# Rework of the expert pipeline's engine order, hi/lo split assignment and token-transpose handoff, with a DVE reorder in attention

A Trainium2 kernel in raw Bass, reviewed for correctness before it was run.

## The reference

~~~python
import jax, jax.numpy as jnp
from jax import lax
import numpy as np
D_MODEL = 1024
BATCH = 1
SEQ = 512
DEPTH = 2
CONV_WIDTH = 3
HEAD_DIM = 64
N_HEADS = D_MODEL // HEAD_DIM
N_KV_GROUPS = 4
HEADS_PER_GROUP = N_HEADS // N_KV_GROUPS
N_BRANCH = 3
N_KV_SLOTS = 2 * N_BRANCH
CMP_BLOCK = 32
CMP_STRIDE = 16
CMP_HIDDEN = 256
SLC_BLOCK = 64
N_SELECT = 16
WINDOW = 512
Q_BLOCK = 128
FORCE_BONUS = 1000.0
ROPE_THETA = 10000.0
N_GROUPS = 4
EXPERTS_PER_GROUP = 8
N_EXPERTS = N_GROUPS * EXPERTS_PER_GROUP
TOP_K_INNER = 2
D_EXPERT = D_MODEL // 2
DISPATCH_ROWS = 256
RMS_EPS = 1e-6
kernel_name = 'hybrid_shortconv_nsa_hmoe'
def rmsnorm(x, g):
    xf = x.astype(jnp.float32)
    y = xf * lax.rsqrt(jnp.mean(xf * xf, axis=-1, keepdims=True) + RMS_EPS)
    return (y * g.astype(jnp.float32)).astype(x.dtype)
def rope(t, positions):
    half = HEAD_DIM // 2
    inv = ROPE_THETA ** (-jnp.arange(half, dtype=jnp.float32) / half)
    ang = positions.astype(jnp.float32)[..., None] * inv
    cos = jnp.cos(ang)[:, :, None, :]
    sin = jnp.sin(ang)[:, :, None, :]
    t1 = t[..., :half].astype(jnp.float32)
    t2 = t[..., half:].astype(jnp.float32)
    return jnp.concatenate([t1 * cos - t2 * sin, t2 * cos + t1 * sin], axis=-1).astype(t.dtype)
def masked_softmax(s, mask):
    s = jnp.where(mask, s.astype(jnp.float32), -jnp.inf)
    m = jnp.max(s, axis=-1, keepdims=True)
    m = jnp.where(jnp.isfinite(m), m, 0.0)
    e = jnp.exp(s - m)
    d = jnp.sum(e, axis=-1, keepdims=True)
    return e / jnp.maximum(d, jnp.float32(1e-30))
def short_conv_mixer(h, w_in, conv_w, w_out):
    d = h.shape[-1]
    proj = h @ w_in
    b_gate, c_gate, v = jnp.split(proj, 3, axis=-1)
    u = c_gate * v
    y = lax.conv_general_dilated(
        u, conv_w.astype(u.dtype)[:, None, :], window_strides=(1,),
        padding=[(CONV_WIDTH - 1, 0)], dimension_numbers=('NWC', 'WIO', 'NWC'),
        feature_group_count=d)
    return (b_gate * y) @ w_out
def nsa_shared_kv(h, positions, w_kv, cmp_pos_k, cmp_w1_k, cmp_w2_k, cmp_pos_v, cmp_w1_v, cmp_w2_v):
    b, s, _ = h.shape
    kv = (h @ w_kv).reshape(b, s, N_KV_SLOTS, N_KV_GROUPS, HEAD_DIM)
    k_c, v_c, k_s, v_s, k_w, v_w = [kv[:, :, i] for i in range(N_KV_SLOTS)]
    k_s = rope(k_s, positions)
    k_w = rope(k_w, positions)
    n_cmp = (s - CMP_BLOCK) // CMP_STRIDE + 1
    idx = jnp.arange(n_cmp)[:, None] * CMP_STRIDE + jnp.arange(CMP_BLOCK)[None, :]
    def compress(t, pos, w1, w2):
        blk = t[:, idx] + pos[None, None, :, None, :]
        blk = blk.transpose(0, 1, 3, 2, 4).reshape(b, n_cmp, N_KV_GROUPS, CMP_BLOCK * HEAD_DIM)
        return jax.nn.gelu(blk @ w1) @ w2
    k_cmp = compress(k_c, cmp_pos_k, cmp_w1_k, cmp_w2_k)
    v_cmp = compress(v_c, cmp_pos_v, cmp_w1_v, cmp_w2_v)
    n_slc = s // SLC_BLOCK
    k_slc = k_s.reshape(b, n_slc, SLC_BLOCK, N_KV_GROUPS, HEAD_DIM).transpose(0, 3, 1, 2, 4)
    v_slc = v_s.reshape(b, n_slc, SLC_BLOCK, N_KV_GROUPS, HEAD_DIM).transpose(0, 3, 1, 2, 4)
    pad = ((0, 0), (WINDOW, 0), (0, 0), (0, 0))
    k_win = jnp.pad(k_w, pad)
    v_win = jnp.pad(v_w, pad)
    return k_cmp, v_cmp, k_slc, v_slc, k_win, v_win
def selection_map(n_cmp, n_slc):
    c0 = jnp.arange(n_cmp) * CMP_STRIDE
    j0 = jnp.arange(n_slc) * SLC_BLOCK
    ov = jnp.minimum(c0[:, None] + CMP_BLOCK, j0[None, :] + SLC_BLOCK) - jnp.maximum(c0[:, None], j0[None, :])
    return jnp.clip(ov, 0).astype(jnp.float32) / CMP_BLOCK
def nsa_attention(h, positions, w_in, w_out, k_cmp, v_cmp, k_slc, v_slc, k_win, v_win):
    b, s, _ = h.shape
    dtype = h.dtype
    qd = N_HEADS * HEAD_DIM
    proj = h @ w_in
    q = proj[..., :qd].reshape(b, s, N_HEADS, HEAD_DIM)
    gates = jax.nn.sigmoid(proj[..., qd:].astype(jnp.float32)).reshape(
        b, s, N_KV_GROUPS, HEADS_PER_GROUP, N_BRANCH)
    scale = HEAD_DIM ** -0.5
    q_rot = (rope(q, positions) * scale).reshape(b, s, N_KV_GROUPS, HEADS_PER_GROUP, HEAD_DIM)
    q_cmp = (q * scale).reshape(b, s, N_KV_GROUPS, HEADS_PER_GROUP, HEAD_DIM)
    n_cmp = k_cmp.shape[1]
    n_slc = k_slc.shape[2]
    n_sel = min(N_SELECT, n_slc)
    cmp_end = jnp.arange(n_cmp) * CMP_STRIDE + CMP_BLOCK - 1
    slc_map = selection_map(n_cmp, n_slc)
    blk_ids = jnp.arange(n_slc)
    bi = jnp.arange(b)[:, None, None, None]
    gi = jnp.arange(N_KV_GROUPS)[None, None, :, None]
    def one_block(i):
        qs = i * Q_BLOCK
        t = qs + jnp.arange(Q_BLOCK)
        qc = lax.dynamic_slice_in_dim(q_cmp, qs, Q_BLOCK, axis=1)
        qr = lax.dynamic_slice_in_dim(q_rot, qs, Q_BLOCK, axis=1)
        gt = lax.dynamic_slice_in_dim(gates, qs, Q_BLOCK, axis=1)
        s_c = jnp.einsum('bqghd,bcgd->bqghc', qc, k_cmp)
        m_c = (cmp_end[None, :] <= t[:, None])[None, :, None, None, :]
        p_c = masked_softmax(s_c, m_c)
        o_c = jnp.einsum('bqghc,bcgd->bqghd', p_c.astype(dtype), v_cmp)
        imp = jnp.einsum('bqghc,cj->bqgj', p_c, slc_map)
        cur = t // SLC_BLOCK
        valid = blk_ids[None, :] * SLC_BLOCK <= t[:, None]
        forced = (blk_ids[None, :] == 0) | (blk_ids[None, :] == cur[:, None]) | (blk_ids[None, :] == cur[:, None] - 1)
        score = jnp.where(valid[None, :, None, :],
                          imp + jnp.where(forced, FORCE_BONUS, 0.0)[None, :, None, :], -1.0)
        _, sel = lax.top_k(score, n_sel)
        k_g = k_slc[bi, gi, sel]
        v_g = v_slc[bi, gi, sel]
        kpos = sel[..., None] * SLC_BLOCK + jnp.arange(SLC_BLOCK)
        s_s = jnp.einsum('bqghd,bqgnkd->bqghnk', qr, k_g).reshape(
            b, Q_BLOCK, N_KV_GROUPS, HEADS_PER_GROUP, n_sel * SLC_BLOCK)
        m_s = (kpos <= t[None, :, None, None, None]).reshape(b, Q_BLOCK, N_KV_GROUPS, 1, n_sel * SLC_BLOCK)
        p_s = masked_softmax(s_s, m_s).reshape(b, Q_BLOCK, N_KV_GROUPS, HEADS_PER_GROUP, n_sel, SLC_BLOCK)
        o_s = jnp.einsum('bqghnk,bqgnkd->bqghd', p_s.astype(dtype), v_g)
        kw = lax.dynamic_slice_in_dim(k_win, qs, Q_BLOCK + WINDOW, axis=1)
        vw = lax.dynamic_slice_in_dim(v_win, qs, Q_BLOCK + WINDOW, axis=1)
        wpos = qs - WINDOW + jnp.arange(Q_BLOCK + WINDOW)
        diff = t[:, None] - wpos[None, :]
        m_w = ((diff >= 0) & (diff < WINDOW) & (wpos[None, :] >= 0))[None, :, None, None, :]
        s_w = jnp.einsum('bqghd,bkgd->bqghk', qr, kw)
        p_w = masked_softmax(s_w, m_w)
        o_w = jnp.einsum('bqghk,bkgd->bqghd', p_w.astype(dtype), vw)
        o = (gt[..., 0:1] * o_c.astype(jnp.float32) + gt[..., 1:2] * o_s.astype(jnp.float32)
             + gt[..., 2:3] * o_w.astype(jnp.float32))
        return o.astype(dtype).reshape(b, Q_BLOCK, qd)
    out = lax.map(one_block, jnp.arange(s // Q_BLOCK))
    out = out.transpose(1, 0, 2, 3).reshape(b, s, qd)
    return out @ w_out
def hier_moe(h, w_rg, b_rg, w_re, b_re, w_gate, w_up, w_down):
    b, s, d = h.shape
    n_tok = b * s
    xf = h.reshape(n_tok, d)
    g_logits = (xf @ w_rg).astype(jnp.float32) + b_rg.astype(jnp.float32)
    g_prob = jax.nn.softmax(g_logits, axis=-1)
    g_top = jnp.argmax(g_logits, axis=-1)
    p_g = jnp.take_along_axis(g_prob, g_top[:, None], axis=1)[:, 0]
    e_logits = ((xf @ w_re).astype(jnp.float32) + b_re.astype(jnp.float32)).reshape(
        n_tok, N_GROUPS, EXPERTS_PER_GROUP)
    chosen = jnp.take_along_axis(e_logits, g_top[:, None, None], axis=1)[:, 0]
    top_vals, top_idx = lax.top_k(chosen, TOP_K_INNER)
    weights = p_g[:, None] * jax.nn.softmax(top_vals, axis=-1)
    expert = g_top[:, None] * EXPERTS_PER_GROUP + top_idx
    a_exp = expert.reshape(-1)
    a_tok = jnp.repeat(jnp.arange(n_tok), TOP_K_INNER)
    a_w = weights.reshape(-1)
    n_asg = n_tok * TOP_K_INNER
    onehot = jax.nn.one_hot(a_exp, N_EXPERTS, dtype=jnp.int32)
    rank = jnp.take_along_axis(jnp.cumsum(onehot, axis=0), a_exp[:, None], axis=1)[:, 0] - 1
    counts = jnp.sum(onehot, axis=0)
    padded = (counts + DISPATCH_ROWS - 1) // DISPATCH_ROWS * DISPATCH_ROWS
    pend = jnp.cumsum(padded)
    pstart = pend - padded
    dest = pstart[a_exp] + rank
    n_chunks = -(-n_asg // DISPATCH_ROWS) + N_EXPERTS
    n_rows = n_chunks * DISPATCH_ROWS
    row_tok = jnp.zeros((n_rows,), jnp.int32).at[dest].set(a_tok)
    row_w = jnp.zeros((n_rows,), jnp.float32).at[dest].set(a_w)
    chunk_exp = jnp.clip(jnp.searchsorted(pend, jnp.arange(n_chunks) * DISPATCH_ROWS, side='right'),
                         0, N_EXPERTS - 1)
    xs = xf[row_tok].reshape(n_chunks, DISPATCH_ROWS, d)
    def run_chunk(args):
        xc, e = args
        return (jax.nn.silu(xc @ w_gate[e]) * (xc @ w_up[e])) @ w_down[e]
    ys = lax.map(run_chunk, (xs, chunk_exp)).reshape(n_rows, d)
    out = jax.ops.segment_sum(ys * row_w[:, None].astype(ys.dtype), row_tok, num_segments=n_tok)
    return out.reshape(b, s, d).astype(h.dtype)
def setup_inputs(seed: int = 0) -> dict:
    key = jax.random.key(seed)
    ks = iter(jax.random.split(key, 32))
    f32 = jnp.float32
    def nrm(shape, scale):
        return jax.random.normal(next(ks), shape, f32) * scale
    d = D_MODEL
    n_a = DEPTH // 2
    n_b = DEPTH - n_a
    gd = N_KV_GROUPS * HEAD_DIM
    qd = N_HEADS * HEAD_DIM
    cin = CMP_BLOCK * HEAD_DIM
    return {
        'x': nrm((BATCH, SEQ, d), 1.0),
        'positions': jnp.tile(jnp.arange(SEQ, dtype=jnp.int32)[None, :], (BATCH, 1)),
        'norm_mix': 1.0 + nrm((DEPTH, d), 0.02),
        'norm_ffn': 1.0 + nrm((DEPTH, d), 0.02),
        'conv_w_in': nrm((n_a, d, 3 * d), d ** -0.5),
        'conv_w': nrm((n_a, CONV_WIDTH, d), CONV_WIDTH ** -0.5),
        'conv_w_out': nrm((n_a, d, d), d ** -0.5),
        'norm_kv': 1.0 + nrm((d,), 0.02),
        'w_kv': nrm((d, N_KV_SLOTS * gd), d ** -0.5),
        'cmp_pos_k': nrm((CMP_BLOCK, HEAD_DIM), 0.1),
        'cmp_w1_k': nrm((cin, CMP_HIDDEN), cin ** -0.5),
        'cmp_w2_k': nrm((CMP_HIDDEN, HEAD_DIM), CMP_HIDDEN ** -0.5),
        'cmp_pos_v': nrm((CMP_BLOCK, HEAD_DIM), 0.1),
        'cmp_w1_v': nrm((cin, CMP_HIDDEN), cin ** -0.5),
        'cmp_w2_v': nrm((CMP_HIDDEN, HEAD_DIM), CMP_HIDDEN ** -0.5),
        'attn_w_in': nrm((n_b, d, qd + N_BRANCH * N_HEADS), d ** -0.5),
        'attn_w_out': nrm((n_b, qd, d), qd ** -0.5),
        'router_group_w': nrm((DEPTH, d, N_GROUPS), d ** -0.5),
        'router_group_b': nrm((DEPTH, N_GROUPS), 0.01),
        'router_expert_w': nrm((DEPTH, d, N_EXPERTS), d ** -0.5),
        'router_expert_b': nrm((DEPTH, N_EXPERTS), 0.01),
        'expert_w_gate': nrm((DEPTH, N_EXPERTS, d, D_EXPERT), d ** -0.5),
        'expert_w_up': nrm((DEPTH, N_EXPERTS, d, D_EXPERT), d ** -0.5),
        'expert_w_down': nrm((DEPTH, N_EXPERTS, D_EXPERT, d), D_EXPERT ** -0.5),
        'norm_final': 1.0 + nrm((d,), 0.02),
    }
def reference(x, positions, norm_mix, norm_ffn, conv_w_in, conv_w, conv_w_out, norm_kv, w_kv,
              cmp_pos_k, cmp_w1_k, cmp_w2_k, cmp_pos_v, cmp_w1_v, cmp_w2_v, attn_w_in, attn_w_out,
              router_group_w, router_group_b, router_expert_w, router_expert_b,
              expert_w_gate, expert_w_up, expert_w_down, norm_final):
    n_a = DEPTH // 2
    shared = None
    for l in range(DEPTH):
        if l < n_a:
            h = rmsnorm(x, norm_mix[l])
            x = x + short_conv_mixer(h, conv_w_in[l], conv_w[l], conv_w_out[l])
        else:
            if shared is None:
                shared = nsa_shared_kv(rmsnorm(x, norm_kv), positions, w_kv, cmp_pos_k, cmp_w1_k, cmp_w2_k,
                                       cmp_pos_v, cmp_w1_v, cmp_w2_v)
            h = rmsnorm(x, norm_mix[l])
            x = x + nsa_attention(h, positions, attn_w_in[l - n_a], attn_w_out[l - n_a], *shared)
        x = x + hier_moe(rmsnorm(x, norm_ffn[l]), router_group_w[l], router_group_b[l],
                         router_expert_w[l], router_expert_b[l],
                         expert_w_gate[l], expert_w_up[l], expert_w_down[l])
    return rmsnorm(x, norm_final)
_drawn_inputs = setup_inputs
def setup_inputs(seed=0):
    import zlib
    import numpy as np
    out = dict(_drawn_inputs(seed))
    spreads = {}
    factors = {'norm_kv': 6.137,
     'cmp_pos_k': 6.974,
     'router_group_b': 24.514,
     'norm_final': 8.478,
     'cmp_pos_v': 6.065}
    for name, (base, spread) in spreads.items():
        noise = np.random.default_rng([zlib.crc32(name.encode()), seed]).standard_normal(out[name].shape)
        drawn = base * np.exp(spread * noise) if base else spread * noise
        out[name] = __import__('jax').numpy.asarray(drawn.astype(out[name].dtype))
    for name, factor in factors.items():
        out[name] = (out[name] * factor).astype(out[name].dtype)
    return out
~~~

## The kernel before

This version failed with a data race:

~~~text
PsumBankConflict: PSUM bank conflict (core 0): DVE READ(ps0) and the earlier Activation READ(ps0) both use PSUM bank 0, partitions 0-31, and nothing orders them: the earlier instruction is Activation instruction #34 and engine DVE is only synchronized with Activation instructions through #33. Two engines may not access one 2048-byte PSUM bank within the same 32-partition quadrant at the same time, reads included and whether or not their bytes overlap (here partitions 0-127 on Activation and 0-127 on DVE): the bank is one single-ported RAM per partition and the hardware does not arbitrate. On trn2 the NEFF runs to completion and NRT reports TRAINIUM_NC_ERROR_TYPE_PSUM_COLLISION (NRT_EXEC_COMPLETED_WITH_ERR, code 1004), a colliding read can return corrupted data and a colliding Activation or DVE write is mostly dropped; measured for every pairing of a PE write, an Activation read or write and a DVE read or write in one block, clean across quadrants and across banks. Order the two with a semaphore wait, or put them on different banks. (neuron-cc's scheduler fences such pairs, in a pass concourse does not run; Tile serializes the accesses to each PSUM bank.)
Prior Instruction I-1142 : ACT Activation wait:S[e0_x_transposed]>=1 out=[dt.float32r@e0_xst_set+1024:[[2048, 128], [128, 4], [1, 64]]] in=[dt.float32@ps0_set+64:[[512, 128], [128, 4], [1, 64]], 0, 1, 0] func=ActivationFunctionType.Copy  update:S[e0_x_hi]++1
[cut]
~~~

Parts that the change does not touch are left out, as marked.

~~~python
from contextlib import ExitStack
import concourse.bass as bass
from concourse import mybir
ALU = mybir.AluOpType
ACT = mybir.ActivationFunctionType
AX = mybir.AxisListType
F32 = mybir.dt.float32
F32R = mybir.dt.float32r
BF16 = mybir.dt.bfloat16
I32 = mybir.dt.int32
U32 = mybir.dt.uint32
P = 128
S = 512
D = 1024
NT = S // P
NK = D // P
EPS = 1e-6
NEG = -1e30
HD = 64
NH = 16
NG = 4
HPG = NH // NG
NBR = 3
CMP = 32
STRIDE = 16
NCMP = (S - CMP) // STRIDE + 1
NBLK = 32
HID = 256
NJ = CMP // 2
SCALE = HD ** -0.5
MAGIC = 12582912.0
PI = 3.141592653589793
PI32 = 3.1415925
TWO_PI = (6.28125, 0.0019354820251464844, -1.7484556025237907e-07)
G = 4
EPG = 8
E = G * EPG
F = D // 2
KF = F // P
C = 64
N_OVF = 2 * S // C
ROWS = (E + N_OVF) * C
NPIECE = 6
PIECE = 2048
# ... lines 45 to 53 left out
def program(nc, a, out):
    with ExitStack() as ctx:
        m = Mem()
        m.a, m.out = a, out
        def sb(name, shape, dt=F32):
            return ctx.enter_context(nc.sbuf_tensor(name, shape, dt))
        def sem(name):
            return ctx.enter_context(nc.semaphore(name))
        m.stage_sems = []
        def stage_sem(name):
            m.stage_sems.append(nc.alloc_semaphore(name=name))
# ... lines 65 to 79 left out
        m.ps = [ctx.enter_context(nc.psum_tensor(f"ps{i}", [P, 512], F32)) for i in range(8)]
        m.slots_y = nc.dram_tensor("slots_y", (ROWS, D), F32, kind="Internal").ap()
# ... lines 82 to 94 left out
def moe(nc, m, L):
    with ExitStack() as ctx:
        w = Weights(nc, m, L, ctx)
        m.xn = ctx.enter_context(nc.sbuf_tensor(f"m{L}_xn", [P, NT, D], F32))
        m.slot = ctx.enter_context(nc.sbuf_tensor(f"m{L}_slot", [P, NT, 2], F32))
# ... lines 100 to 178 left out
def conv_mixer(nc, m):
    a = m.a
    CW = 256
    NCH = D // CW
    with ExitStack() as ctx:
        def sb(name, shape, dt=F32):
            return ctx.enter_context(nc.sbuf_tensor(name, shape, dt))
# ... lines 186 to 207 left out
        def _(sp):
# ... lines 209 to 220 left out
            for rows in blank:
                sp.dma_start(rows, zero[:]).then_inc(s_blank, 16)
            sp.wait_ge(s_blank, 16 * len(blank))
        @block.scalar
        def _(act):
# ... lines 226 to 305 left out
def router(nc, m, L, w):
    a = m.a
    with ExitStack() as ctx:
        def sb(name, shape, dt=F32):
            return ctx.enter_context(nc.sbuf_tensor(f"r{L}_{name}", shape, dt))
        def sem(name):
            return m.sem(f"r{L}_{name}")
        NL = G + E
# ... lines 314 to 440 left out
            own.step(dve.tensor_reduce(c1[4][:], t4[1][:], AX.X, ALU.add))
            dve.wait_ge(s_e, 2)
            own.step(dve.tensor_scalar(c1[5][:], c1[3][:], 1.0, None, ALU.add))
            own.step(dve.tensor_tensor(c1[4][:], c1[4][:], c1[5][:], ALU.mult))
            own.step(dve.reciprocal(m.wts[:, :, 0], c1[4][:]))
            own.step(dve.tensor_tensor(m.wts[:, :, 1], m.wts[:, :, 0], c1[3][:], ALU.mult))
            own.step(dve.tensor_tensor(tab[:], inc[0:1, :].unsqueeze(1).broadcast_to([1, N_OVF, E]),
                                       m.iota[0:1, 0:N_OVF].unsqueeze(2).broadcast_to([1, N_OVF, E]), ALU.is_le))
            own.step(dve.memset(tabf[:, 0:1], float(E - 1)))
            own.step(dve.tensor_reduce(tabf[:, 1:], tab[:], AX.X, ALU.add))
            own.step(dve.tensor_scalar(tabf[:], tabf[:], float(E - 1), None, ALU.min))
            own.step(dve.tensor_copy(m.ovf_e[:], tabf[:]))
            own.step(dve.tensor_copy(m.novf[:], inc[0:1, E - 1:E]))
        @block.gpsimd
        def _(pool):
            w.split_first(pool, "pool")
def may_wait(eng, s, v):
    if not isinstance(v, int) or v > 0:
        eng.wait_ge(s, v)
GATE, DOWN, UP = (0, 1), (2, 3), (4, 5)
HI = ("act", "act", "dve", "act", "dve", "act")
LO = ("dve", "dve", "dve", "pool", "dve", "dve")
class Weights:
    def __init__(self, nc, m, L, ctx):
        self.m, self.L, self.parts = m, L, {}
        self.s_hi = {"act": m.sem(f"w{L}_hi_act"), "dve": m.sem(f"w{L}_hi_dve")}
        self.s_lo = {"dve": m.sem(f"w{L}_lo_dve"), "pool": m.sem(f"w{L}_lo_pool")}
        self.s_used = m.sem(f"w{L}_used")
        self.make_room(nc, ctx, "gate_up", GATE + UP)
    def make_room(self, nc, ctx, name, pieces):
        hi, lo = (ctx.enter_context(nc.sbuf_tensor(f"w{self.L}_{name}_{part}", [P, len(pieces), PIECE], F32R))
                  for part in ("hi", "lo"))
        for n, k in enumerate(pieces):
            self.parts[k] = (hi[:, n, :], lo[:, n, :])
    def made(self, eng, table, c, k, last=False):
        who, first_step = table[k], isinstance(c, int) and c == 0
        down = sum(table[q] == who for q in DOWN)
        before = [q for q in range(k) if not (last and q in GATE) and not (first_step and q in DOWN)]
        first = 0 if first_step else c * table.count(who) - down
        may_wait(eng, (self.s_hi if table is HI else self.s_lo)[who],
                 first + sum(table[q] == who for q in before) + 1)
    def used(self, eng, c, k, last=False):
        if isinstance(c, int) and c < 0 or isinstance(c, int) and c == 0 and k in DOWN:
            return
        if isinstance(c, int) and c == 0:
            eng.wait_ge(self.s_used, {0: 1, 1: 2, 4: 3, 5: 4}[k])
        else:
            eng.wait_ge(self.s_used, c * NPIECE - 2 + k + 1 - (2 if last else 0))
    def split(self, eng, who, c, k, last=False):
        raw, (hi, lo) = self.m.raw[:, k, :], self.parts[k]
        if HI[k] == who:
            may_wait(eng, self.m.load[self.L][k], (c if k in DOWN else c + 1) * 16)
            self.used(eng, c - 1, k)
            h = eng.activation(hi, raw, ACT.Copy) if who == "act" else eng.tensor_copy(hi, raw)
            h.then_inc(self.s_hi[who], 1)
        if LO[k] == who:
            self.made(eng, HI, c, k, last)
            self.used(eng, c - 1, k)
            eng.tensor_tensor(lo, raw, hi.bitcast(F32), ALU.subtract).then_inc(self.s_lo[who], 1)
    def load(self, sp, c, k, q, e):
        self.made(sp, LO, c - 1, k)
        sp.dma_start(self.m.raw[:, k, :], piece_src(self.m, self.L, q, e)).then_inc(self.m.load[self.L][k], 16)
    def split_first(self, eng, who):
        for k in GATE + UP:
            self.split(eng, who, 0, k)
    def load_second(self, sp):
        for k, q in zip(GATE + UP, range(4)):
            self.load(sp, 1, k, q, 1)
def experts(nc, m, L, w):
    with ExitStack() as ctx:
        def sb(name, shape, dt=F32):
            return ctx.enter_context(nc.sbuf_tensor(f"e{L}_{name}", shape, dt))
        def sem(name):
            return m.sem(f"e{L}_{name}")
        H = 2 * C
        FH = F // 2
        pick = sb("pick", [P, NT, H])
        second = sb("second", [P, NT, H])
        xst = sb("xst", [P, 2, NK, H], F32R)
        w.make_room(nc, ctx, "down", DOWN)
        part = sb("part", [P, 2, FH])
        gate = sb("gate", [P, FH])
# ... lines 523 to 528 left out
        s_st, s_eq, s_pick, s_moved = sem("y_out"), sem("slot_equal"), sem("picked"), sem("slot_moved")
        s_xt, s_xhi, s_xlo = sem("x_transposed"), sem("x_hi"), sem("x_lo")
        s_used = w.s_used
        s_part = [sem("gate_part"), sem("up_part")]
# ... lines 533 to 536 left out
        ps_x, ps_gu, ps_h, ps_y = m.ps[0:2], m.ps[2:4], m.ps[4], m.ps[5:7]
        wait, made, used = may_wait, w.made, w.used
        def pe_rows(pe, i, half):
            wait(pe, s_pick, i + 1)
            wait(pe, s_xlo, i * 2)
            for k in range(4 * half, 4 * half + 4):
                for t in range(NT):
                    mm = pe.matmul(ps_x[k // 4][:, (k % 4) * P:(k % 4 + 1) * P], m.xn[:, t, k::NK], pick[:, t, :],
                                   start=(t == 0), stop=(t == NT - 1))
            if half:
                mm.then_inc(s_xt, 1)
        def pe_gate_up(pe, c, u, i, pieces):
            wait(pe, s_xlo, c + 1)
            for b, k in enumerate(pieces):
                made(pe, LO, c, k)
                if b == 0:
                    wait(pe, s_sum[i], c)
                for kk in range(4):
                    for part in range(2):
                        mm = pe.matmul(ps_gu[i][:], xst[:, u, 4 * b + kk, :], w.parts[k][part][:, kk * F:(kk + 1) * F],
                                       start=(b == 0 and kk == 0 and part == 0),
                                       stop=(b == 1 and kk == 3 and part == 1))
                mm.then_inc(s_used, 1)
        def pe_down(pe, c, last=False):
            wait(pe, s_h, c)
            wait(pe, s_hlo, c - 1)
            for k in range(2):
                mm = pe.transpose(ps_h[:, k * P:(k + 1) * P], hid[:, k::2], m.ident[:])
            mm.then_inc(s_ht, 1)
            wait(pe, s_hlo, c)
            wait(pe, s_y, c - 1)
            for h, k in enumerate(DOWN):
                made(pe, LO, c, k, last)
                for kk in range(2):
                    for part in range(2):
                        for n in range(2):
                            mm = pe.matmul(ps_y[n][:], hst[:, kk, h, :],
                                           w.parts[k][part][:, kk * D + n * 512:kk * D + (n + 1) * 512],
                                           start=(h == 0 and kk == 0 and part == 0),
                                           stop=(h == 1 and kk == 1 and part == 1))
                mm.then_inc(s_used, 1)
        def pe_step(pe, c, u):
            start = isinstance(c, int) and c == 0
            if start:
                pe_rows(pe, 0, 0)
                pe_rows(pe, 0, 1)
            pe_gate_up(pe, c, u, 0, GATE)
            if u == 1:
                pe_rows(pe, (c + 1) // 2 if isinstance(c, int) else (c + 1) >> 1, 1)
            if not start:
                pe_down(pe, c)
            if u == 0:
                pe_rows(pe, 1 if start else (c >> 1) + 1, 0)
            pe_gate_up(pe, c, u, 1, UP)
        def act_hi(act, c, k, last=False):
            if HI[k] == "act":
                w.split(act, "act", c, k, last)
        def act_part(act, c, i, at, k, last=False):
            used(act, at, k)
            wait(act, s_sum[i], c)
            act.activation(part[0:C, i, :], ps_gu[i][C:H, 0:FH], ACT.Copy)
            act.activation(part[C:H, i, :], ps_gu[i][0:C, FH:F], ACT.Copy).then_inc(s_part[i], 1)
        def act_h_hi(act, c):
            wait(act, s_ht, c)
            used(act, c - 1, DOWN[1])
            act.activation(hst[:, :, :, 0:C], ps_h[:, 0:2 * P].rearrange("p (k h c) -> p k h c", k=2, h=2),
                           ACT.Copy).then_inc(s_hhi, 1)
        def act_y(act, c, last=False):
            used(act, c, DOWN[1], last)
            wait(act, s_y, c - 1)
            for n in range(2):
                act.activation(ypart[:, n * 512:(n + 1) * 512], ps_y[n][C:H, :], ACT.Copy).then_inc(s_yp, 1)
            wait(act, s_y, c)
            act.dma_start(m.slots_y[bass.ds(c * C - C, C), :], yrow[:]).then_inc(s_st, 16)
        def rows_view(c, u):
            return [(b, ps_x[b][:].rearrange("p (k u c) -> p k u c", k=4, u=2)[:, :, u, :],
                     xst[:, u, 4 * b:4 * b + 4, :]) for b in range(2)]
        def act_x_hi(act, c, u):
            wait(act, s_xt, (c // 2 if isinstance(c, int) else c >> 1) + 1)
            used(act, c - 2, UP[1])
            for b, src, dst in rows_view(c, u):
                act.activation(dst[:, :, 0:C], src, ACT.Copy).then_inc(s_xhi, 1)
        def act_step(act, c, u):
            start = isinstance(c, int) and c == 0
            if start:
                act_x_hi(act, 0, 0)
                act_x_hi(act, 1, 1)
            else:
                for k in GATE:
                    act_hi(act, c, k)
                if u == 0:
                    act_x_hi(act, c + 1, 1)
            if not start:
                act_part(act, c - 1, 1, c - 1, UP[1])
                act_hi(act, c, DOWN[0])
                if not (isinstance(c, int) and c == 1):
                    act_y(act, c - 1)
                act_hi(act, c, DOWN[1])
                act_hi(act, c, UP[0])
            act_part(act, c, 0, c, GATE[1])
            if not start:
                act_h_hi(act, c)
            wait(act, s_sum[0], c + 1)
            wait(act, s_h, c)
            act.activation(act_g[:], gate[:], ACT.Silu).then_inc(s_sg, 1)
            if not start:
                act_hi(act, c, UP[1])
            if u == 1:
                act_x_hi(act, c + 1, 0)
        def act_tail(act, c):
            act_part(act, c - 1, 1, c - 1, UP[1])
            for k in DOWN:
                act_hi(act, c, k, True)
            act_h_hi(act, c)
            act_y(act, c - 1)
            act_y(act, c, True)
        split = w.split
        def dve_sum(dve, c, i, dst):
            wait(dve, s_part[i], c + 1)
            wait(dve, (s_sg, s_h)[i], c)
            dve.tensor_tensor(dst[0:C, :], ps_gu[i][0:C, 0:FH], part[0:C, i, :], ALU.add)
            dve.tensor_tensor(dst[C:H, :], ps_gu[i][C:H, FH:F], part[C:H, i, :], ALU.add).then_inc(s_sum[i], 1)
        def dve_hidden(dve, c):
            dve_sum(dve, c - 1, 1, up)
            wait(dve, s_sum[1], c)
            wait(dve, s_sg, c)
            wait(dve, s_ht, c - 1)
            dve.tensor_tensor(hid[:], act_g[:], up[:], ALU.mult).then_inc(s_h, 1)
        def dve_h_lo(dve, c):
            wait(dve, s_hhi, c)
            dve.tensor_tensor(hst[:, :, :, C:H], ps_h[:, 0:2 * P].rearrange("p (k h c) -> p k h c", k=2, h=2),
                              hst[:, :, :, 0:C].bitcast(F32), ALU.subtract).then_inc(s_hlo, 1)
        def dve_y(dve, c):
            wait(dve, s_yp, 2 * c)
            wait(dve, s_st, 16 * c - 16)
            for n in range(2):
                o = dve.tensor_tensor(yrow[:, n * 512:(n + 1) * 512], ps_y[n][0:C, :],
                                      ypart[:, n * 512:(n + 1) * 512], ALU.add)
            o.then_inc(s_y, 1)
        def dve_pick(dve, i):
            wait(dve, s_xt, i)
            wait(dve, s_moved, i)
            slots = m.iota[:].unsqueeze(1).broadcast_to([P, NT, H])
            for k, dst in enumerate((pick, second)):
                e = dve.tensor_tensor(dst[:], slots, m.slot[:, :, k:k + 1].broadcast_to([P, NT, H]), ALU.is_equal)
            e.then_inc(s_eq, 1)
        def dve_x_lo(dve, c, u):
            wait(dve, s_xhi, c * 2 + 2)
            for b, src, dst in rows_view(c, u):
                o = dve.tensor_tensor(dst[:, :, C:H], src, dst[:, :, 0:C].bitcast(F32), ALU.subtract)
            o.then_inc(s_xlo, 1)
        def dve_step(dve, c, u):
            start = isinstance(c, int) and c == 0
            if start:
                dve_pick(dve, 0)
                dve_x_lo(dve, 0, 0)
                dve_x_lo(dve, 1, 1)
                dve_pick(dve, 1)
            else:
                if u == 0:
                    dve_pick(dve, (c >> 1) + 1)
                for k in GATE:
                    split(dve, "dve", c, k)
                if u == 0:
                    dve_x_lo(dve, c + 1, 1)
                if not (isinstance(c, int) and c == 1):
                    dve_y(dve, c - 1)
                dve_hidden(dve, c)
                split(dve, "dve", c, DOWN[0])
            dve_sum(dve, c, 0, gate)
            if not start:
                split(dve, "dve", c, DOWN[1])
                dve_h_lo(dve, c)
                for k in UP:
                    split(dve, "dve", c, k)
            if u == 1:
                dve_x_lo(dve, c + 1, 0)
        def dve_tail(dve, c):
            dve_hidden(dve, c)
            for k in DOWN:
                split(dve, "dve", c, k, True)
            dve_y(dve, c - 1)
            dve_h_lo(dve, c)
            dve_y(dve, c)
        def pool_pick(pool, i):
            wait(pool, s_eq, i + 1)
            pool.tensor_tensor(pick[:], pick[:], second[:], ALU.add).then_inc(s_pick, 1)
            pool.tensor_scalar(m.slot[:], m.slot[:], float(H), None, ALU.subtract).then_inc(s_moved, 1)
        def pool_step(pool, c, u):
            if isinstance(c, int) and c == 0:
                pool_pick(pool, 0)
                pool_pick(pool, 1)
            elif u == 0:
                pool_pick(pool, (c >> 1) + 1)
            if not (isinstance(c, int) and c == 0):
                for k in range(NPIECE):
                    split(pool, "pool", c, k)
        def pool_tail(pool, c):
            for k in DOWN:
                split(pool, "pool", c, k, True)
            pool.wait_ge(s_st, c * 16)
        sp_load = w.load
# ... lines 739 to 745 left out
        def pipeline(eng, step, tail):
            step(eng, 0, 0)
            step(eng, 1, 1)
            with eng.Fori(1, E // 2) as i:
                step(eng, i * 2, 0)
                step(eng, i * 2 + 1, 1)
            n = eng.value_load(m.novf[0:1, 0:1], min_val=0, max_val=N_OVF)
            with eng.If(0 < n):
                with eng.Fori(0, N_OVF // 4) as quad:
                    with eng.If(quad * 4 < n):
                        with eng.Fori(0, 2) as pair:
                            j = quad * 4 + pair * 2
                            with eng.If(j < n):
                                step(eng, j + E, 0)
                            with eng.If(j + 1 < n):
                                step(eng, j + (E + 1), 1)
            tail(eng, n + E)
        block = ctx.enter_context(nc.Block())
        @block.sync
        def _(sp):
            def expert(i):
                return sp.value_load(m.ovf_e[0:1, bass.ds(i, 1)], min_val=0, max_val=E - 1)
            sp_step(sp, 2, 2, 1)
            with sp.Fori(3, E) as c:
                sp_step(sp, c, c, c - 1)
            n = sp.value_load(m.novf[0:1, 0:1], min_val=0, max_val=N_OVF)
            with sp.If(0 < n):
                with sp.Fori(0, N_OVF // 4) as quad:
                    with sp.If(quad * 4 < n):
                        with sp.Fori(0, 4) as i:
                            j = quad * 4 + i
                            with sp.If(j < n):
                                sp_step(sp, j + E, expert(j + 1), expert(j))
            e = expert(n)
# ... lines 780 to 793 left out
def combine(nc, m, L):
    with ExitStack() as ctx:
        rows = ctx.enter_context(nc.sbuf_tensor(f"k{L}_rows", [P, NT, 2, D], F32))
        junk = ctx.enter_context(nc.sbuf_tensor(f"k{L}_junk", [P, D], F32))
# ... lines 798 to 818 left out
def final_norm(nc, m):
    with ExitStack() as ctx:
        gb = ctx.enter_context(nc.sbuf_tensor("f_gb", [P, D], F32))
        y = ctx.enter_context(nc.sbuf_tensor("f_y", [P, NT, D], F32))
        tmp = ctx.enter_context(nc.sbuf_tensor("f_tmp", [P, NT], F32))
        nrm = Norm(m, "f", 4)
        s_gb, s_out = m.sem("f_gain_in"), m.sem("f_out")
        block = ctx.enter_context(nc.Block())
        out = m.out.rearrange("b (t p) d -> t p (b d)", p=P)
        @block.sync
# ... lines 829 to 844 left out
N_SHARED = 2
def shared_kv(nc, m, ctx):
    a = m.a
    def keep(name, shape, dt=F32):
        return ctx.enter_context(nc.sbuf_tensor("a_" + name, shape, dt))
# ... lines 850 to 857 left out
    with ExitStack() as both:
        def shared(name, shape):
            return both.enter_context(nc.sbuf_tensor("c2_" + name, shape, F32))
# ... lines 861 to 868 left out
        for stage, letter in ((norm_and_project, "b_"), (compress, "z_")):
            with ExitStack() as tmp:
                def sb(name, shape, dt=F32):
                    return tmp.enter_context(nc.sbuf_tensor(letter + name, shape, dt))
                stage(nc, m, sb, z)
def norm_and_project(nc, m, sb, z):
    a = m.a
    NF = 4 + 4 + 8
# ... lines 877 to 880 left out
    wk = m.raw[:, 0:2, :].rearrange("p b (k n) -> p b k n", k=NK)
    wv = m.raw[:, 2:4, :].rearrange("p b (k n) -> p b k n", k=NK)
    wg = sb("wg", [P, NK, NH * NBR])
    rope = sb("rope", [P, 2, S])
    perm = sb("perm", [P, P])
    raw = sb("rawk", [P, 2, S])
    prod = sb("prod", [P, 2, S])
    xn = m.qr[:].rearrange("p k s -> p (k s)").rearrange("p (t d) -> p t d", t=NT)
    small = sb("tmp", [P, NT])
    posi = sb("posi", [P, S], I32)
    freq = sb("freq", [P, 1])
    ang = m.qr[:, 0:3, :]
    gtmp = sb("gtmp", [P, NT, NH * NBR])
    nrm = Norm(m, "b", 2)
    s_gain, s_wg, s_z, s_two, s_pos = m.sem("b_gain_in"), m.sem("b_gate_w_in"), m.sem("b_cmp_in"), m.sem("b_two"), m.sem("b_pos_in")
    s_wk = [m.sem(f"b_wk{i}") for i in range(2)]
    s_wv = m.sem("b_wv_in")
    s_feat, s_tok = m.sem("b_features"), m.sem("b_tokens")
    s_raw, s_swap, s_rot = m.sem("b_raw"), m.sem("b_swapped"), m.sem("b_rotated")
    s_own, s_sin, s_ang, s_perm = m.sem("b_own2"), m.sem("b_sin"), m.sem("b_angles"), m.sem("b_perm")
    s_cv, s_v, s_g, s_ge = m.sem("b_cv"), m.sem("b_v"), m.sem("b_gate"), m.sem("b_gate_exp")
    block_of = nc.Block()
    cols = [("w_kv", 0), ("w_kv", 256), ("w_kv", 512), ("w_kv", 1024)] + [("attn_w_in", 256 * i) for i in range(4)]
    def weight(name, c, n):
        w = a[name] if name == "w_kv" else a[name][0]
        return w.rearrange("(p k) c -> p k c", k=NK)[:, :, c:c + n]
    rotated = list(range(4, NF))
    with block_of as block:
        @block.sync
        def _(sp):
            def feature_weights(n):
                name, c = cols[n]
                sp.dma_start(wk[:, n % 2, :, :], weight(name, c, 256)).then_inc(s_wk[n % 2], 16)
            with nc.allow_non_contiguous_dma(reason="small vectors"):
                sp.dma_start(gain[:, 0, :], a["norm_kv"].rearrange("(p k) -> p k", k=NK)).then_inc(s_gain, 16)
                sp.dma_start(gain[:, 1, :], a["norm_mix"][1].rearrange("(p k) -> p k", k=NK)).then_inc(s_gain, 16)
                feature_weights(0)
                feature_weights(1)
                sp.dma_start(posi[:], a["positions"].broadcast_to([P, S])).then_inc(s_pos, 16)
                for i in range(4):
                    sp.dma_start(freq[32 * i:32 * i + 32, :], a["inv_freq"].rearrange("(p a) -> p a", a=1)
                                 ).then_inc(s_pos, 16)
                sp.dma_start(wv[:, 0, :, :], weight("w_kv", 768, 256)).then_inc(s_wv, 16)
                sp.dma_start(wv[:, 1, :, :], weight("w_kv", 1280, 256)).then_inc(s_wv, 16)
                sp.dma_start(wg[:], weight("attn_w_in", NH * HD, NH * NBR)).then_inc(s_wg, 16)
                for i, c in enumerate("kv"):
                    sp.dma_start(z.w2[:, i], a[f"cmp_w2_{c}"].rearrange("(k p) n -> p k n", p=P)).then_inc(s_z, 16)
                    sp.dma_start(z.pos[:, i], a[f"cmp_pos_{c}"].rearrange("(j two) d -> (two d) j", two=2)
                                 ).then_inc(s_z, 16)
                sp.dma_start(m.raw[:, 4:6, :].rearrange("p h (j n) -> p (h j) n", n=HID),
                             a["cmp_w1_k"].rearrange("(j p) n -> p j n", p=P)).then_inc(m.w1_in, 16)
            for n in range(2, len(cols)):
                sp.wait_ge(s_feat, 2 * (n - 1))
                feature_weights(n)
# ... lines 935 to 944 left out
        def _(act):
# ... lines 946 to 951 left out
            for i in range(NF):
# ... lines 953 to 955 left out
                else:
                    if i >= 6 and i < 8:
                        act.wait_ge(s_rot, i - 5)
                    dst = raw[:, i % 2, :] if i < 8 else m.q[:, i - 8, :]
                    act.activation(dst, m.ps[i % 4][:], ACT.Copy).then_inc(s_raw, 1)
            for t in range(NT):
                act.wait_ge(s_g, t + 1)
            act.activation(gtmp[:], gtmp[:], ACT.Exp, scale=-1.0).then_inc(s_ge, 1)
        @block.vector
        def _(dve):
# ... lines 966 to 1075 left out
def compress(nc, m, sb, z):
    NB = NG * NCMP
# ... lines 1078 to 1084 left out
    with nc.Block() as block:
# ... lines 1086 to 1114 left out
        def _(act):
            for i in range(2):
                act.wait_ge(s_hs, i + 1)
                act.activation(t1[0:NB, i, :], t1[0:NB, i, :], ACT.Tanh, scale=(2 / PI) ** 0.5).then_inc(s_th, 1)
        @block.tensor
        def _(pe):
# ... lines 1121 to 1141 left out
def attention(nc, m):
    a = m.a
    with ExitStack() as ctx:
        def sb(name, shape, dt=F32):
            return ctx.enter_context(nc.sbuf_tensor("t_" + name, shape, dt))
# ... lines 1147 to 1165 left out
        BY_ACT = (1, 2, 3)
# ... lines 1167 to 1170 left out
        before = [sum(t + 1 for t, g, b in steps[:i]) for i in range(len(steps) + 1)]
        def half_of(i, half):
            n = steps[i][0] + 1
            return range((n + 1) // 2) if half == 0 else range((n + 1) // 2, n)
# ... lines 1175 to 1192 left out
        def _(pe):
# ... lines 1194 to 1229 left out
            def scores(i, pair):
# ... lines 1231 to 1240 left out
                for h in (2 * pair, 2 * pair + 1):
                    pe.matmul(m.ps[h][:, t * P:n], m.identb[:], causal[:], start=False, stop=True).then_inc(s_sc, 1)
            def values(i, half):
                for j in half_of(i, half):
                    n = before[i] + j
                    if n >= 2:
                        pe.wait_ge(s_prT_lo, n - 1)
                    for h in range(HPG):
                        if j == 0:
                            same = [x for x in range(HPG) if (x in BY_ACT) == (h in BY_ACT)]
                            pe.wait_ge(s_scaled[h in BY_ACT], len(same) * i + same.index(h) + 1)
                        tr = pe.transpose(m.ps[4 + n % 2][:, h * P:(h + 1) * P], pr[:, i % 3, h, j * P:(j + 1) * P],
                                          m.ident[:])
                    tr.then_inc(s_tr, 1)
            def product(i, half):
                t, g, b = steps[i]
                o = i // N_SHARED
# ... lines 1258 to 1276 left out
            pe.wait_ge(s_wo, 16)
            pe.wait_ge(s_oT, len(steps) // N_SHARED)
            project_out(pe, m, oT, wout, s_o)
        @block.vector
        def _(dve):
# ... lines 1282 to 1310 left out
            def maxima(i, pair):
                t, g, b = steps[i]
                for h in (2 * pair, 2 * pair + 1):
                    dve.wait_ge(s_sc, HPG * i + h + 1)
# ... lines 1315 to 1317 left out
                dve.tensor_scalar(pair_mx, pair_mx, -SCALE, None, ALU.mult).then_inc(s_mx, 1)
            def scale(i):
                t, g, b = steps[i]
                dve.wait_ge(s_ex, HPG * (i + 1))
                own.step(dve.tensor_scalar(sm[:, i % 3, :], sm[:, i % 3, :], 1e-30, None, ALU.max))
# ... lines 1323 to 1326 left out
                for h in range(HPG):
                    if h not in BY_ACT:
                        p = pr[:, i % 3, h, 0:(t + 1) * P]
                        dve.tensor_scalar(p, p, sm[:, i % 3, h:h + 1], None, ALU.mult).then_inc(s_scaled[0], 1)
            def low_parts(i, half):
                for j in half_of(i, half):
                    n = before[i] + j
                    dve.wait_ge(s_prT_hi, n + 1)
                    dve.tensor_tensor(prT_lo[:, i % 2, j, :], m.ps[4 + n % 2][:], prT_hi[:, i % 2, j, :].bitcast(F32),
                                      ALU.subtract).then_inc(s_prT_lo, 1)
            def out(o):
                t, g = o // NG, o % NG
                dve.wait_ge(s_pv, N_SHARED * (o + 1))
                dve.wait_ge(s_co, t + 1)
                for part in range(2):
                    src = m.ps[6 + o % 2][HD * part:HD * part + HD, :].rearrange("p (j two q) -> p j two q", j=2, two=2)
                    for odd in range(2):
                        dst = oT[64 * odd:64 * odd + 64, 2 * g:2 * g + 2, t * P:(t + 1) * P]
                        c = dve.tensor_tensor(dst, src[:, :, odd, :], dst, ALU.add)
                    if part == 0:
                        own.step(c)
                c.then_inc(s_oT, 1)
            for i in range(len(steps) + 3):
                for half in range(2):
                    if i < len(steps):
                        maxima(i, half)
                    if 2 <= i < len(steps) + 2:
                        low_parts(i - 2, half)
                    if half == 0 and 1 <= i <= len(steps):
                        scale(i - 1)
                if i >= 4 and (i - 4) % N_SHARED == 0:
                    out((i - 4) // N_SHARED)
            add_residual(dve, m, s_o, s_res)
        @block.scalar
        def _(act):
            def cmp_exp(t):
                act.wait_ge(s_cmx, t + 1)
                act.activation(pc[:, t % 2, :, :], pc[:, t % 2, :, :], ACT.Exp, scale=SCALE).then_inc(s_cex, 1)
            def cmp_transposed(t):
                act.wait_ge(s_ctr, t + 1)
                if t >= 2:
                    act.wait_ge(s_cpv, t - 1)
                act.activation(pcT[:, t % 2, :, :].rearrange("p g q -> p (g q)"), m.ps[4 + t % 2][:],
                               ACT.Copy).then_inc(s_cT, 1)
            def cmp_out(t):
                act.wait_ge(s_cpv, t + 1)
                for i in range(2):
                    c = act.activation(oT[:, 4 * i:4 * i + 4, t * P:(t + 1) * P],
                                       m.ps[6 + i][:].rearrange("p (j q) -> p j q", j=4), ACT.Copy)
                c.then_inc(s_co, 1)
            for t in range(NT + 2):
# ... lines 1378 to 1383 left out
            def exps(i, pair):
                t, g, b = steps[i]
                if i >= 3 and pair == 0:
                    act.wait_ge(s_tr, before[i - 2])
                n = (t + 1) * P
                act.wait_ge(s_mx, 2 * i + pair + 1)
                for h in (2 * pair, 2 * pair + 1):
                    act.activation(pr[:, i % 3, h, 0:n], m.ps[h][:, 0:n], ACT.Exp, bias=mx[:, i % 2, h:h + 1],
                                   scale=SCALE, accum_out=sm[:, i % 3, h:h + 1]).then_inc(s_ex, 1)
            def scale_by_act(i):
                act.wait_ge(s_factor, i + 1)
                for h in BY_ACT:
                    p = pr[:, i % 3, h, 0:(steps[i][0] + 1) * P]
                    act.activation(p, p, ACT.Copy, scale=sm[:, i % 3, h:h + 1]).then_inc(s_scaled[1], 1)
            def high_parts(i, half):
                if i >= 2 and half == 0:
                    act.wait_ge(s_pv, i - 1)
                for j in half_of(i, half):
                    n = before[i] + j
                    act.wait_ge(s_tr, n + 1)
                    act.activation(prT_hi[:, i % 2, j, :], m.ps[4 + n % 2][:], ACT.Copy).then_inc(s_prT_hi, 1)
            for i in range(len(steps) + 2):
                for half in range(2):
                    if i >= 2:
                        high_parts(i - 2, half)
                    if half == 1 and 1 <= i <= len(steps):
                        scale_by_act(i - 1)
                    if i < len(steps):
                        exps(i, half)
            sum_squares(act, m, s_sq, pc[:].rearrange("p b h c -> p (b h c)"), lambda t: act.wait_ge(s_res, 2 * t + 2))
_INS = ["x", "positions", "norm_mix", "norm_ffn", "conv_w_in", "conv_w", "conv_w_out", "norm_kv", "w_kv",
# ... lines 1415 to 1417 left out
def kernel(**inputs):
    import numpy as np
    import concourse.bacc as bacc
    from concourse.bass_utils import run_bass_kernel_spmd
    nc = bacc.Bacc("TRN2", target_bir_lowering=False, num_devices=1)
    arrays = {f"in_{name}": np.ascontiguousarray(inputs[name]) for name in _INS}
    half = HD // 2
    arrays["in_inv_freq"] = (np.float32(10000.0) ** (-np.arange(half, dtype=np.float32) / np.float32(half)))
    a = {name[3:]: nc.dram_tensor(name, v.shape, mybir.dt.from_np(v.dtype), kind="ExternalInput").ap()
         for name, v in arrays.items()}
    out = nc.dram_tensor("out_0", (1, S, D), F32, kind="ExternalOutput").ap()
# ... lines 1429 to 1432 left out
~~~

## The change

The change makes ScalarE and VectorE take turns on the two PSUM banks that hold the gathered token rows, since both read them to make the high and low fp32r parts. It also moves the low-part subtraction of the second gate piece from VectorE to GpSimd. The per-step order on ScalarE and VectorE is rearranged so that the hidden activation of the previous expert is ready sooner. In attention, VectorE now issues the softmax scaling before the low parts of the transposed probabilities.

~~~diff
--- before.py
+++ after.py
@@ -458,9 +458,9 @@
     if not isinstance(v, int) or v > 0:
         eng.wait_ge(s, v)
 GATE, DOWN, UP = (0, 1), (2, 3), (4, 5)
 HI = ("act", "act", "dve", "act", "dve", "act")
-LO = ("dve", "dve", "dve", "pool", "dve", "dve")
+LO = ("dve", "pool", "dve", "pool", "dve", "dve")
 class Weights:
     def __init__(self, nc, m, L, ctx):
         self.m, self.L, self.parts = m, L, {}
         self.s_hi = {"act": m.sem(f"w{L}_hi_act"), "dve": m.sem(f"w{L}_hi_dve")}
@@ -590,9 +590,9 @@
             pe_gate_up(pe, c, u, 1, UP)
         def act_hi(act, c, k, last=False):
             if HI[k] == "act":
                 w.split(act, "act", c, k, last)
-        def act_part(act, c, i, at, k, last=False):
+        def act_part(act, c, i, at, k):
             used(act, at, k)
             wait(act, s_sum[i], c)
             act.activation(part[0:C, i, :], ps_gu[i][C:H, 0:FH], ACT.Copy)
             act.activation(part[C:H, i, :], ps_gu[i][0:C, FH:F], ACT.Copy).then_inc(s_part[i], 1)
@@ -613,27 +613,25 @@
                      xst[:, u, 4 * b:4 * b + 4, :]) for b in range(2)]
         def act_x_hi(act, c, u):
             wait(act, s_xt, (c // 2 if isinstance(c, int) else c >> 1) + 1)
             used(act, c - 2, UP[1])
+            wait(act, s_xlo, c)
             for b, src, dst in rows_view(c, u):
                 act.activation(dst[:, :, 0:C], src, ACT.Copy).then_inc(s_xhi, 1)
         def act_step(act, c, u):
             start = isinstance(c, int) and c == 0
             if start:
                 act_x_hi(act, 0, 0)
                 act_x_hi(act, 1, 1)
             else:
-                for k in GATE:
-                    act_hi(act, c, k)
+                act_hi(act, c, GATE[0])
+                act_hi(act, c, GATE[1])
+                act_part(act, c - 1, 1, c - 1, UP[1])
                 if u == 0:
                     act_x_hi(act, c + 1, 1)
-            if not start:
-                act_part(act, c - 1, 1, c - 1, UP[1])
-                act_hi(act, c, DOWN[0])
                 if not (isinstance(c, int) and c == 1):
                     act_y(act, c - 1)
                 act_hi(act, c, DOWN[1])
-                act_hi(act, c, UP[0])
             act_part(act, c, 0, c, GATE[1])
             if not start:
                 act_h_hi(act, c)
             wait(act, s_sum[0], c + 1)
@@ -694,22 +692,20 @@
                 dve_pick(dve, 1)
             else:
                 if u == 0:
                     dve_pick(dve, (c >> 1) + 1)
-                for k in GATE:
-                    split(dve, "dve", c, k)
+                split(dve, "dve", c, GATE[0])
+                dve_hidden(dve, c)
+                if not (isinstance(c, int) and c == 1):
+                    dve_y(dve, c - 1)
                 if u == 0:
                     dve_x_lo(dve, c + 1, 1)
-                if not (isinstance(c, int) and c == 1):
-                    dve_y(dve, c - 1)
-                dve_hidden(dve, c)
                 split(dve, "dve", c, DOWN[0])
             dve_sum(dve, c, 0, gate)
             if not start:
-                split(dve, "dve", c, DOWN[1])
                 dve_h_lo(dve, c)
-                for k in UP:
-                    split(dve, "dve", c, k)
+                split(dve, "dve", c, UP[0])
+                split(dve, "dve", c, UP[1])
             if u == 1:
                 dve_x_lo(dve, c + 1, 0)
         def dve_tail(dve, c):
             dve_hidden(dve, c)
@@ -898,15 +894,14 @@
     s_feat, s_tok = m.sem("b_features"), m.sem("b_tokens")
     s_raw, s_swap, s_rot = m.sem("b_raw"), m.sem("b_swapped"), m.sem("b_rotated")
     s_own, s_sin, s_ang, s_perm = m.sem("b_own2"), m.sem("b_sin"), m.sem("b_angles"), m.sem("b_perm")
     s_cv, s_v, s_g, s_ge = m.sem("b_cv"), m.sem("b_v"), m.sem("b_gate"), m.sem("b_gate_exp")
-    block_of = nc.Block()
     cols = [("w_kv", 0), ("w_kv", 256), ("w_kv", 512), ("w_kv", 1024)] + [("attn_w_in", 256 * i) for i in range(4)]
     def weight(name, c, n):
         w = a[name] if name == "w_kv" else a[name][0]
         return w.rearrange("(p k) c -> p k c", k=NK)[:, :, c:c + n]
     rotated = list(range(4, NF))
-    with block_of as block:
+    with nc.Block() as block:
         @block.sync
         def _(sp):
             def feature_weights(n):
                 name, c = cols[n]
@@ -1349,12 +1344,12 @@
             for i in range(len(steps) + 3):
                 for half in range(2):
                     if i < len(steps):
                         maxima(i, half)
+                    if half == 0 and 1 <= i <= len(steps):
+                        scale(i - 1)
                     if 2 <= i < len(steps) + 2:
                         low_parts(i - 2, half)
-                    if half == 0 and 1 <= i <= len(steps):
-                        scale(i - 1)
                 if i >= 4 and (i - 4) % N_SHARED == 0:
                     out((i - 4) // N_SHARED)
             add_residual(dve, m, s_o, s_res)
         @block.scalar
~~~

## The check

The check is the build for the chip, then a run in the instruction-level simulator with its race detector on. The run must end, and the outputs must be finite and agree with the reference within bounds. The ways it can end:

A. it passes
B. a data race: two accesses to the same memory (SBUF, PSUM or DRAM) that nothing orders, a PSUM bank conflict among them
C. a semaphore race: a wait that different increments can meet, or an increment or clear that is not ordered with a wait and can change what the wait sees
D. deadlock or hang: instructions wait on each other for ever, whether the build finds the cycle, the simulator stops, or the run times out
E. NaN or inf turns up in an output or on the way
F. wrong values: finite, but they differ from the reference by more than the check allows
G. a read of memory that was never written or still holds another tile's data, or an access out of bounds
H. the build refuses the kernel: no space, an operand or instruction that the hardware rules do not allow, or a check of the builder such as low-precision accumulation
I. the chip stops the program with an error

## The review, before the run

**Gathered rows, ps0 and ps1 (highest risk).** The PSUM page of the Trainium skill says that two engines may not touch one bank in one quadrant at once, reads included.
- `act_x_hi(c)` now has `wait(act, s_xlo, c)`, and `dve_x_lo(c)` waits for `s_xhi` at 2c+2.
- At the start, `act_x_hi(0,0)` brings `s_xhi` to 2 and `dve_x_lo(0,0)` brings `s_xlo` to 1. Only then may `act_x_hi(1,1)` read ps0. That closes the reported pair.
- In the loop the chain is hi(2i), lo(2i), hi(2i+1), lo(2i+1). PE overwrites the banks only after `wait(pe, s_xlo, i * 2)` in `pe_rows`. Each pair of readers and the next writer are ordered.

**Does the new wait close a cycle?**
- In an even step, `act_x_hi(c+1,1)` needs `s_xlo >= c+1`. That is `dve_x_lo(c,0)`, the last act of DVE step c-1.
- In an odd step, `act_x_hi(c+1,0)` needs `dve_x_lo(c,1)`, from the middle of DVE step c-1.
- Both lie a step back, so no cycle forms.

**Step order, step c.**
- DVE `dve_hidden(c)` needs `act_part(c-1,1)`, which ACT now issues before `act_x_hi` and `act_y`. It also needs Silu of step c-1 and `s_ht >= c-1`.
- `dve_y(c-1)` needs `s_yp` from `act_y(c-1)`. That call then waits for `s_y >= c-1`, which only `dve_y` supplies. Nothing later on ACT is needed.
- `dve_sum(c,0)` needs `act_part(c,0)`, hence PE's gate matmuls, hence LO(c,0) from DVE and LO(c,1) from Pool. Both are issued early.
- `dve_h_lo(c)` needs `act_h_hi(c)`, hence the transposes, hence `s_h = c`, set before it.
- LO(c,5) needs ACT's HI(c,5), after Silu(c), after `dve_sum(c,0)`. No cycle.
- The tail order is unchanged and consistent.

**Split counts with the new `LO`.**
- DVE makes pieces 0, 2, 4, 5 and Pool makes 1, 3.
- In step 0 the router's `split_first` makes DVE 0, 4, 5 (3 counts) and Pool 1 (1 count).
- At c=1 `made` starts from 4-1=3 for DVE and 2-1=1 for Pool, which match.
- In the tail, Pool has 2c-1 and piece 3 is waited for at 2c. DVE has 4c-1 and piece 2 at 4c.
- The removed DVE `DOWN[1]` split and the removed ACT `DOWN[0]` and `UP[0]` splits did nothing, since the tables give those pieces to other engines.

**Piece 1 buffers.** Pool waits for ACT's HI before reading `raw` and `hi`. SP reloads `raw` only after `made(sp, LO, c - 1, k)`. ACT rewrites `hi` after `used`, and PE reached `used` only after Pool's LO. This is safe.

**Other banks.** ps2 and ps3 go `s_used`, `s_part`, `s_sum`, then PE again. ps4 goes `s_ht`, `s_hhi`, `s_hlo`. ps5 and ps6 go `s_used`, `s_yp`, `s_y`. All hold after the reorder.

**Same-engine hazards.** The VectorE page of the Trainium skill warns that program order alone does not make a read after write safe. `up` is guarded by the waits on `s_sum[1]` and `s_h`, and piece 2's high part by `made(eng, HI, ...)`. `yrow` is guarded by `s_st`, with one store in flight at a time.

**Attention.** `low_parts(i-2,0)` already waited for `high_parts(i-2,0)`, which ACT issues after `exps(i-1,1)`. So `scale(i-1)` in front of it waits for nothing new among the visible waits. PE transposes still wait explicitly for `s_prT_lo` and `s_scaled`, and `mx` reuse is still covered by the earlier `s_ex` wait.

**Build and numerics.** The dropped `last` argument has no caller. The Pool subtract to F32R has the form already used for piece 3. No arithmetic or shape changes. Creating the `Block` inside the `with` is equivalent.

**Least trusted.** The stages after the first expert block are the weak point: the earlier run stopped there, and parts of SP's and PE's code are not shown.

Chances: A 80%, B 7%, C 2%, D 5%, E 1%, F 3%, G 1%, H 1%, I 0%.

Forecast: A.

## The result

The version passed the check.

## Why

**The pair that failed before.** The old report names an Activation read at `ps0_set+64` that writes `e0_xst_set+1024`. `xst` holds 8 × 128 = 1024 elements per `u`, and the 64-column offset selects `u = 1`. That is the first activation of `act_x_hi(act, 1, 1)`, the third of the hi copies. DVE was synchronized through the instruction before it, which fits `wait(dve, s_xhi, c * 2 + 2)` = 2 in `dve_x_lo(dve, 0, 0)`.

The new `wait(act, s_xlo, c)` makes that third copy wait for `s_xlo >= 1`. The increment sits on the second subtraction of `dve_x_lo(0, 0)`, so both of its PSUM reads are over. Without the line, the earlier run shows the result: a bank conflict.

For even `c` the line is redundant. `s_xt` for that pair comes from `pe_rows`, which already waited for `s_xlo >= i * 2`. It carries the odd calls, where no PE write separates the two turns.

**Why the new wait does not hang.** For `c` it asks for the previous low part, never its own. In step 2, `act_x_hi(3, 1)` needs `s_xlo >= 3`, the last act of DVE step 1. A wait for `c + 1` would hang: `dve_x_lo(c)` waits for `act_x_hi(c)` (not run).

**The changed step order.** In an ordinary step from c = 2 on, ACT runs `act_part(c - 1, 1, ...)`, then in even steps `act_x_hi`, then `act_y(c - 1)`. DVE runs `dve_hidden(c)`, then `dve_y(c - 1)`, then in even steps `dve_x_lo`.
- `dve_hidden` needs `act_part`, which comes first on ACT.
- The last wait in `act_y(c - 1)` is `wait(act, s_y, c)` with its own `c`, here c - 1, just before its store; `dve_y(c - 1)` meets it after `dve_hidden`.

Had `act_part` stood after `act_y`, ACT would wait for `dve_y`, which stands behind `dve_hidden`, which waits for `act_part` (not run).

**The moved low part.** `split` tests `LO[k] == who`, and `made` counts from the same table, so one entry moves both the work and the waits.
- Pool now makes pieces 1 and 3. Step 0 gives 1 count, because `w.split_first(pool, "pool")` was already called in the router.
- Steps 0 to c-1 give 1 + 2(c-1) = 2c-1, which is what `made` starts from. Piece 1 is then 2c and piece 3 is 2c+1. In the tail, piece 3 is 2c.
- DVE makes 0, 2, 4, 5, so it stands at 4c-1 before step c.
- Each engine takes its pieces in ascending order, which `made` requires. Without the Pool call in the router, `made(pe, LO, 0, 1)` would never be met (not run).

The removed `act_hi` calls for pieces 2 and 4 and the removed DVE split of piece 3 selected no work under these tables.

**Raw buffer of piece 1.** `load` refills it only after `self.made(sp, LO, c - 1, k)`, now Pool's count. Pool reads it after ACT's high part, which waited for the load.

**Attention.** `scale(i - 1)` waits for the exponentials of step i-1. ACT issues these before `high_parts(i - 2, 0)`, which `low_parts(i - 2, 0)` needs anyway. The swap therefore adds no wait that was not already implied by the lines printed.

**What the evidence does not settle.** Parts of SP's and PE's code are left out. The pass does not say how many overflow chunks the inputs produced, so that path rests on reading the counts. Whether the odd calls inside the loop would also conflict without the new wait was not run. No time was shown.

## On a chip

The PSUM page of the Trainium skill says that a collision on a chip gives error 1004 and can give wrong data, so the new wait matters there too, and nothing shown tested it on a chip. By the SBUF page of that skill, the Pool subtraction and DVE instructions with two SBUF inputs take turns on a shared port; from that page this is a cost in time, and whether the new split is faster is not shown.

## The review in hindsight

The forecast was right. The deciding step was the chain "hi(2i), lo(2i), hi(2i+1), lo(2i+1)" together with the check that each new wait in the loop reaches a step back, so it both closes the reported conflict and forms no cycle. The split counts settled the next risk: with Pool at 1 after step 0 and DVE at 3, the changed table agrees with `made`.

Two points could have been sharper. The review treated all calls of `act_x_hi` alike, although the wait is redundant for even `c`, while for odd `c` no other printed wait orders the two turns. It also tied the reported pair to `act_x_hi(1,1)` without decoding the failing instruction's offsets, which confirm it. Neither affects the outcome.

## What to carry to other kernels

When two engines read one PSUM bank within the same 32-partition quadrant in turn, give each turn a wait in both directions unless something else already orders the two turns, since the skill counts read against read as a collision. Make the new wait ask for the other engine's previous turn, and check that nothing ahead of that turn in that engine's order waits for work that stands behind the new wait. When work moves between engines, recount every semaphore from the first step through the tail, including any prologue call that must already exist for the new owner.
